# A change to a kernel

A Trainium2 kernel in Tile. Each change is traced through the code before it is run; then its result is given, and at the end why.

## The inputs

From the reference program:

~~~python
D_MODEL = 1024
BATCH = 1
SEQ = 1024
DEPTH = 1
HD = 64
QBLK = 128
A_GROUPS = 3
A_HEADS = 8
A_PATTERNS = ((128, 1), (512, 4), (2048, 16))
A_QKV_W = A_GROUPS * A_HEADS * HD
BRANCH_W = A_HEADS * HD
B_HEADS = 8
B_KV = 2
NSA_CMP_BLK = 32
NSA_CMP_STRIDE = 16
NSA_CMP_HIDDEN = 256
NSA_SEL_BLK = 64
NSA_N_SEL = 16
NSA_WINDOW = 512
C_HEADS = 8
C_KV = 2
C_WINDOW = 128
N_BRANCH = 3
DEEPNORM_ALPHA = (2 * DEPTH) ** 0.25
DEEPNORM_BETA = (8 * DEPTH) ** -0.25
LN_EPS = 1e-5
NEG = -1e30
FORCE_SCORE = 1e4
ATTN_SCALE = HD ** -0.5
IN_WIDTHS = (A_QKV_W, A_QKV_W, A_QKV_W, BRANCH_W,
             B_HEADS * HD, B_KV * HD, B_KV * HD, B_KV * HD, B_KV * HD, B_KV * HD, B_KV * HD,
             BRANCH_W, B_HEADS * 3,
             C_HEADS * HD, C_KV * HD, C_KV * HD, BRANCH_W,
             N_BRANCH * D_MODEL)
IN_COLS = sum(IN_WIDTHS)
kernel_name = "hybrid_dilated_nsa_swa_gated_deepnorm"
_drawn_inputs = setup_inputs
def setup_inputs(seed: int = 0) -> dict:
    key = jax.random.key(seed)
    ks = jax.random.split(key, 11)
    x = jax.random.normal(ks[0], (BATCH, SEQ, D_MODEL), jnp.float32)
    w_in = jax.random.normal(ks[1], (DEPTH, D_MODEL, IN_COLS), jnp.float32) * D_MODEL ** -0.5
    b_in = 0.02 * jax.random.normal(ks[2], (DEPTH, IN_COLS), jnp.float32)
    w_cmp1 = jax.random.normal(ks[3], (DEPTH, 2, NSA_CMP_BLK * HD, NSA_CMP_HIDDEN), jnp.float32) * (NSA_CMP_BLK * HD) ** -0.5
    w_cmp2 = jax.random.normal(ks[4], (DEPTH, 2, NSA_CMP_HIDDEN, HD), jnp.float32) * NSA_CMP_HIDDEN ** -0.5
    cmp_pos = 0.02 * jax.random.normal(ks[5], (DEPTH, 2, NSA_CMP_BLK, HD), jnp.float32)
    sinks = 0.5 * jax.random.normal(ks[6], (DEPTH, C_HEADS), jnp.float32)
    w_branch = jax.random.normal(ks[7], (DEPTH, N_BRANCH, BRANCH_W, D_MODEL), jnp.float32) * (BRANCH_W ** -0.5 * DEEPNORM_BETA)
    w_out = jax.random.normal(ks[8], (DEPTH, D_MODEL, D_MODEL), jnp.float32) * (D_MODEL ** -0.5 * DEEPNORM_BETA)
    ln_g = 1.0 + 0.02 * jax.random.normal(ks[9], (DEPTH, D_MODEL), jnp.float32)
    ln_b = 0.02 * jax.random.normal(ks[10], (DEPTH, D_MODEL), jnp.float32)
    return {"x": x, "w_in": w_in, "b_in": b_in, "w_cmp1": w_cmp1, "w_cmp2": w_cmp2,
            "cmp_pos": cmp_pos, "sinks": sinks, "w_branch": w_branch, "w_out": w_out,
            "ln_g": ln_g, "ln_b": ln_b}
def setup_inputs(seed=0):
    import zlib
    import numpy as np
    out = dict(_drawn_inputs(seed))
    spreads = {}
    factors = {'b_in': 8.0, 'cmp_pos': 64.0, 'sinks': 23.617, 'ln_g': 8.107, 'ln_b': 8.315}
    for name, (base, spread) in spreads.items():
        noise = np.random.default_rng([zlib.crc32(name.encode()), seed]).standard_normal(out[name].shape)
        drawn = base * np.exp(spread * noise) if base else spread * noise
        out[name] = __import__('jax').numpy.asarray(drawn.astype(out[name].dtype))
    for name, factor in factors.items():
        out[name] = (out[name] * factor).astype(out[name].dtype)
    return out
~~~

## The kernel

This version passes the check below. Parts that the changes do not touch are left out, as marked.

~~~python
from contextlib import ExitStack
import numpy as np
import concourse.bass as bass
import concourse.tile as tile
from concourse import mybir
from concourse._compat import with_exitstack
F32 = mybir.dt.float32
F32R = mybir.dt.float32r
AF = mybir.ActivationFunctionType
OP = mybir.AluOpType
PSUM = bass.MemoryType.PSUM
P = 128
S = 1024
D = 1024
KT = 8
NB = 8
BIG = 1.0e30
INIT = 3.0e38
ALPHA = 2.0 ** 0.25
EPS = 1e-5
SEL_W, CMP_W = 1024, 120
TILES = {}
# ... lines 23 to 31 left out
    TILES[_x] = _n
# ... lines 33 to 35 left out
        TILES[_x, _p] = _n
# ... lines 37 to 41 left out
NT = _n
# ... lines 43 to 46 left out
    at = dict(zip(names, np.concatenate([[0], np.cumsum(w)[:-1]])))
    cols = np.zeros((NT, P), np.int64)
    i = np.arange(P)
    for key, n in TILES.items():
        if isinstance(key, str):
            cols[n] = at[key] + i
        elif key[0] in ("aq", "ak", "av"):
# ... lines 54 to 82 left out
    rows = (p >= 31).astype(f)
    return np.concatenate([ident, rows, sel, far, cmp_, g1, g2, g0, c], axis=1)
C_ID, C_ROW, C_SEL = 0, 128, 129
C_A = C_SEL + SEL_W + P + CMP_W
C_C = C_A + 768
B_STRIP = SEL_W + P + CMP_W
NG, NH, NE, NPS = 23, 36, 4, 4
LAG_MID, LAG_BACK = 3.5, 2.0
NWOP = 9
C1, C2 = 2, 4
AHEAD, AHEAD_LAST, Y_FIRST = 2, 2, "b"
A_BR = dict(by_tile=1, wide=True)
C_BR = dict(by_tile=1)
NPR = 3
C_FIRST, B_FIRST = (2, 0), (5, 3)
A_FILL = {(0, 0): 1, (0, 2): 2, (0, 3): 3, (0, 4): 3, (0, 5): 1, (0, 6): 1, (0, 7): 1, (3, 5): 1, (3, 7): 1}
T_FILL = ((0, 1), (1, 1), (1, 1), (1, 2))
ORDER = {"c": ((0, 1, 2, 3), (4, 5, 6, 7)), "b": ((0, 1, 2, 3), (6, 7, 4, 5))}
@with_exitstack
def trunk(ctx: ExitStack, tc: tile.TileContext, xt, x, w, wg, bt, bv, bg, w1, w2, pos, sinks, wbr, wout,
          lng, lnb, const, out):
    nc = tc.nc
    a_slope = [float(2.0 ** (-8.0 * (i + 1) / 24)) for i in range(24)]
    b_slope = [float(2.0 ** -(i + 1)) for i in range(8)]
    cpool = ctx.enter_context(tc.tile_pool(name="cpool", bufs=1))
    dpsum = tc.tile_pool(name="psum", bufs=8, space=PSUM)
    psum = dpsum.__enter__()
    dram = ctx.enter_context(tc.tile_pool(name="dram", bufs=1, space=bass.MemoryType.DRAM))
    ident = cpool.tile([P, P], F32, name="ident")
    btile = cpool.tile([P, NT], F32, name="btile")
    sink = cpool.tile([P, 8], F32, name="sink")
    nsink = cpool.tile([P, 8], F32, name="nsink")
    gts = cpool.tile([P, 8, 24], F32, name="gts")
    rowm = cpool.tile([P, 1], F32, name="rowm")
    ydram, ystored = {}, {}
    hdram = {}
    def load(dst, src):
        nc.sync.dma_start(out=dst, in_=src)
    def store(dst, src):
        nc.sync.dma_start(out=dst, in_=src)
    free = {"act": 0.0, "dve": 0.0, "pool": 0.0, "now": 0.0}
    def busy(e, us):
        free[e] = max(free[e], free["now"]) + us
    def pick(**us):
        e = min(us, key=lambda k: max(free[k], free["now"]) + us[k])
        busy(e, us[e])
        return e
    def width(ap):
        return int(np.prod(ap.shape[1:])) / 1000.0
    def evac_copy(o, i):
        n = width(i)
        if pick(act=0.05 + 0.84 * n, dve=0.07 + 1.04 * n) == "act":
            nc.scalar.copy(o, i)
        else:
            nc.vector.tensor_copy(o, i)
    def high(o, i):
        n = width(i)
        if pick(act=0.1 + 0.84 * n, dve=0.07 + 0.53 * n) == "act":
            nc.scalar.copy(o, i)
        else:
            nc.vector.tensor_copy(o, i)
    def combine(op, o, a, b):
        n = width(a)
        e = nc.gpsimd if pick(dve=0.07 + 1.04 * n, pool=0.1 + 2.2 * n) == "pool" else nc.vector
        e.tensor_tensor(o, a, b, op=op)
    def split(o_hi, o_lo, i):
        high(o_hi, i)
        combine(OP.subtract, o_lo, i, o_hi.bitcast(F32))
    def mm3(ps, hi, lo, mh, ml, first, last):
        n = len(mh)
        for k in range(n):
            h, l = hi[:, k * P:(k + 1) * P], lo[:, k * P:(k + 1) * P]
            nc.tensor.matmul(ps, h, mh[k], start=(first and k == 0), stop=False, skip_group_check=True)
            nc.tensor.matmul(ps, h, ml[k], start=False, stop=False, skip_group_check=True)
            nc.tensor.matmul(ps, l, mh[k], start=False, stop=(last and k == n - 1), skip_group_check=True)
    XOPS = ("b11", "t4", "b22", "t3", "b21", "t2", "t1")
    dpool = tc.tile_pool(name="dpool", bufs=2)
    dp = dpool.__enter__()
    xh, xl = {}, {}
    for o in XOPS:
        xh[o] = [dp.tile([P, 512], F32R, name=f"xh_{o}{j}", bufs=1) for j in range(4)]
        xl[o] = [dp.tile([P, 512], F32R, name=f"xl_{o}{j}", bufs=1) for j in range(4)]
    pairs = [(("mg", 0, 0), ("mg", 0, 1)), (("mg", 0, 2), ("mg", 0, 3)), (("cq", 0), ("cq", 1)), (("cq", 2), ("cq", 3)), ("ck", "cv")]
    for p in (0, 2):
        for g in range(3):
            pairs += [((t, p, g), (t, p + 1, g)) for t in ("aq", "ak")]
# ... lines 169 to 172 left out
    for b in range(3):
        pairs += [(("mg", b, d), ("mg", b, d + 1)) for d in range(0, 8, 2) if b or d > 2]
    order = pairs[::-1]
    def weights(n1, n2):
        return dp.tile([P, 2, 1024], F32, tag="raw", name=f"w{n1}", bufs=2), n1, n2
    def wsplit(v, o, n, hi, lo, e):
        both = dp.tile([P, 2, 512], F32R, tag="wop", name=f"{o}_{n}", bufs=NWOP)
        hi[o], lo[o] = both[:, 0], both[:, 1]
        nc.scalar.copy(hi[o], v)
        e.tensor_sub(lo[o], v, hi[o].bitcast(F32))
    def w_sums(v, raw, e):
        v["a11"], v["a12"], v["a22"] = raw[:, 0, :512], raw[:, 0, 512:], raw[:, 1, 512:]
        e.tensor_add(v["s1"], raw[:, 1, :512], v["a22"])
        e.tensor_sub(v["s2"], v["s1"], v["a11"])
        e.tensor_sub(v["s4"], v["a12"], v["s2"])
        e.tensor_sub(v["s3"], v["a11"], raw[:, 1, :512])
    def xsplit(o, j, v):
        nc.scalar.copy(xh[o][j], v)
        nc.vector.tensor_sub(xl[o][j], v, xh[o][j].bitcast(F32))
    def two(tag, name, bufs):
        t_ = dp.tile([P, 2, 512], F32, tag=tag, name=name, bufs=bufs)
        return t_[:, 0], t_[:, 1]
    wgt = dp.tile([P, 4 * KT, 32], F32, tag="tm", name="wgt", bufs=3)[:, :KT]
    load(wgt, wg)
    gp = psum.tile([P, NB, 24], F32, tag="ps", name="gp")
    early = []
    def start_pair(k1, k2):
        raw, n1, n2 = weights(TILES[k1], TILES[k2])
        load(raw[:, 0], w[n1])
        u = {"raw": raw, "hi": {}, "lo": {}, "done": 0}
        u["ps"] = [psum.tile([P, 512], F32, tag="ps", name=f"de{n1}_{i}") for i in range(2)]
        for i, o in enumerate(("a11", "a12")):
            wsplit(raw[:, 0, i * 512:(i + 1) * 512], o, n1, u["hi"], u["lo"], nc.vector)
        early.append(u)
    ts = []
    def tsplits():
        j, v = ts.pop(0)
        for o in ("t2", "t1", "t3", "t4"):
            xsplit(o, j, v[o])
    for j in range(4):
        r = []
        for i in range(2):
            if 2 * j + i < 5:
                t_ = dp.tile([P, S], F32, tag="out", name=f"xr{i}{j}", bufs=5)
                load(t_, xt[j + 4 * i])
                r.append((t_[:, :512], t_[:, 512:]))
            else:
                t_ = dp.tile([P, 2, 512], F32, tag="wop", name=f"xr{i}{j}", bufs=NWOP)
# ... lines 221 to 234 left out
        nc.vector.tensor_sub(v["t1"], r[0][1], v["b11"])
        nc.vector.tensor_sub(v["t2"], v["b22"], v["t1"])
        nc.vector.tensor_sub(v["t3"], v["b22"], r[0][1])
        nc.vector.tensor_sub(v["t4"], v["b21"], v["t2"])
# ... lines 239 to 249 left out
        if j == 3:
            load(btile, bt)
            for i, (u, (k1, k2)) in enumerate(zip(early, order)):
# ... lines 253 to 256 left out
                u["ps"].append(psum.tile([P, 512], F32, tag="ps", name=f"de{TILES[k1]}_2"))
# ... lines 258 to 260 left out
    def small_setup():
        load(ident, const[:, C_ID:C_ID + P])
        load(rowm, const[:, C_ROW:C_ROW + 1])
        load(sink, sinks.to_broadcast([P, 8]))
        nc.vector.tensor_scalar(nsink, sink, -1.0, None, op0=OP.mult)
    def gates_b():
        bgb = dp.tile([P, 24], F32, tag="sel2", name="bgb", bufs=1)
        load(bgb, bg.to_broadcast([P, 24]))
        nc.vector.tensor_tensor(gts, gp, bgb[:, None, :].to_broadcast([P, 8, 24]), op=OP.add)
        nc.scalar.activation(gts, gts, AF.Tanh, scale=0.5)
        nc.vector.tensor_scalar(gts, gts, 0.5, 0.5, op0=OP.mult, op1=OP.add)
        nc.vector.tensor_scalar(gts[:, 0, 0:24:3], gts[:, 0, 0:24:3], rowm, None, op0=OP.mult)
    def stack(key, o):
        hi = [dp.tile([P, S], F32R, tag="out", name="hi", bufs=5) for s in range(2)]
        half_ = [(slice(0, 64), slice(64, 128)), (slice(64, 128), slice(0, 64))]
        if key[0] == "aq":
            def view(t):
                return t.rearrange("p (b i r) -> p b r i", b=8, r=4)
            for t, (a, b) in zip(hi, half_):
                to = t.rearrange("p (b r i) -> p b r i", b=8, r=4)
                nc.scalar.copy(to[a], view(o)[a])
                nc.vector.tensor_sub(to[b], view(o)[a], to[a].bitcast(F32))
            return hi
        if key[0] in ("bq", "cq"):
            for s, (t, (a, b)) in enumerate(zip(hi, half_)):
                c = -0.125 / b_slope[key[1] + 4 * s]
                nc.scalar.mul(t[a], o[a], c)
                nc.vector.scalar_tensor_tensor(t[b], o[a], c, t[a].bitcast(F32), op0=OP.mult, op1=OP.subtract)
            return hi
        lo = [o.bitcast(F32R), dp.tile([P, S], F32R, tag="out", name="lo", bufs=5)]
        for s in range(2):
            nc.scalar.copy(hi[s][half_[s][0]], o[half_[s][0]])
        for s in (1, 0):
            a, b = half_[s]
            nc.vector.tensor_copy(hi[s][b], hi[s][a].bitcast(F32))
            nc.vector.tensor_sub(lo[s][a], o[a], hi[s][a].bitcast(F32))
            nc.vector.tensor_copy(lo[s][b], lo[s][a].bitcast(F32))
        return hi + lo
    def early_sums(u, k1, c1):
        n1 = TILES[k1]
        u["c1"] = c1
        nc.scalar.copy(u["c1"], u["ps"][0])
        u["o1"] = dp.tile([P, S], F32, tag="out", name=f"o{n1}", bufs=5)
        nc.vector.scalar_tensor_tensor(u["o1"][:, :512], u["ps"][1], btile[:, n1:n1 + 1], u["c1"],
                                       op0=OP.add, op1=OP.add)
    def dense_pair(k1, k2, queue, u):
        n1, n2 = TILES[k1], TILES[k2]
        if u:
            raw, hi, lo = u["raw"], u["hi"], u["lo"]
        else:
            raw, hi, lo = weights(n1, n2)[0], {}, {}
            load(raw[:, 0], w[n1])
            load(raw[:, 1], w[n2])
        if k1[0] == "aq":
            nc.vector.tensor_scalar(raw, raw, -0.125, None, op0=OP.mult)
            b1, b2 = btq[:, n1:n1 + 1], btq[:, n2:n2 + 1]
        else:
            b1, b2 = btile[:, n1:n1 + 1], btile[:, n2:n2 + 1]
        v = u["v"] if u else dict(zip(("s1", "s2", "s3", "s4"), two("st", f"s12_{n1}", 2) + two("st", f"s34_{n1}", 2)))
        def split(o):
            wsplit(v[o], o, n1, hi, lo, nc.vector if u is early[0] else nc.gpsimd)
        if not u:
            v["a11"] = raw[:, 0, :512]
            split("a11")
            w_sums(v, raw, nc.vector)
        for o in ("s2", "s1", "s3", "a22") if u else ("s2", "s1", "a12", "s3", "s4", "a22"):
            split(o)
        ps = [u and i == 0 or psum.tile([P, 512], F32, tag="ps", name=f"dn{n1}_{i}") for i in range(5)]
        tm = dict(zip(("c1", "c5", "c2", "c3"), two("tm", f"c15{n1}", 3) + two("tm", f"c23{n1}", 3)))
        def prod(i, a, b, first, last):
            mm3(ps[i], hi[a], lo[a], xh[b], xl[b], first, last)
        o1 = u["o1"] if u else dp.tile([P, S], F32, tag="out", name=f"o{n1}", bufs=5)
        o2 = dp.tile([P, S], F32, tag="out", name=f"o{n2}", bufs=5)
        def half(o, h, key, src):
            r = fold(key)
            if r > 1:
                return (o.rearrange("p (r c) -> p c r", r=r)[:, h * 512 // r:(h + 1) * 512 // r],
                        src.rearrange("p (c r) -> p c r", r=r))
            return o[:, h * 512:(h + 1) * 512], src
        c1 = tm["c1"]
        if u:
            c1 = u["c1"]
# ... lines 343 to 355 left out
        if u:
            d = half(o1, 1, k1, ps[2])[0]
            nc.vector.tensor_add(d, d, half(o1, 1, k1, ps[2])[1])
        else:
            prod(0, "a12", "b21", False, True)
            d, e = half(o1, 0, k1, ps[0])
            nc.scalar.activation(d, e, AF.Identity, bias=b1, scale=1.0)
        prod(3, "s3", "t3", True, True)
        nc.vector.tensor_add(tm["c3"], ps[3], tm["c2"])
        d, e = half(o2, 1, k2, tm["c3"])
        nc.gpsimd.tensor_add(d, e, half(o2, 1, k2, tm["c5"])[1])
        if not u:
            prod(2, "s4", "b22", False, True)
            d, e = half(o1, 1, k1, ps[2])
            nc.vector.scalar_tensor_tensor(d, e, b1, half(o1, 1, k1, tm["c2"])[1], op0=OP.add, op1=OP.add)
        prod(4, "a22", "t4", True, True)
        d, e = half(o2, 0, k2, ps[4])
        nc.vector.scalar_tensor_tensor(d, e, b2, half(o2, 0, k2, tm["c3"])[1], op0=OP.add, op1=OP.add)
        for k, o in ((k1, o1), (k2, o2)):
            if k[0] in ("bq", "cq") or k in ("bsk", "bwk", "ck") or k[0] in ("aq", "ak") and k[2] == 0:
                parts = stack(k, o)
                hdram[k] = [dram.tile([P, S], F32, name=f"h{TILES[k]}_{i}") for i in range(len(parts))]
                for t_, h_ in zip(hdram[k], parts):
                    queue.dma_start(out=t_, in_=h_.bitcast(F32))
                continue
            if k in ("bsv", "bwv", "cv"):
                turning.append((k, o))
                continue
            if k[0] == "mg":
                nc.scalar.activation(o, o, AF.Tanh, scale=0.5)
            elif k[0] in ("ag", "bg", "cg"):
                t_ = dp.tile([P, S], F32, tag="out", name="gt", bufs=5)
                nc.scalar.activation(t_, o, AF.Tanh, scale=0.5)
                nc.vector.scalar_tensor_tensor(t_, t_, 1.0, o, op0=OP.add, op1=OP.mult)
                o = t_
            hdram[k] = dram.tile([P, S], F32, name=f"h{TILES[k]}")
            queue.dma_start(out=hdram[k], in_=o)
    def dense_values(g):
        ns = [TILES["av", p, g] for p in range(4)]
        raws = [weights(n, n)[0] for n in ns[::2]]
        for i, n in enumerate(ns):
            load(raws[i // 2][:, i % 2], w[n])
        bias = dp.tile([P, 2, 512], F32, tag="out", name=f"vb{g}", bufs=5)
        load(bias[:, 0], bv[g:g + 1].to_broadcast([P, 512]))
        nc.gpsimd.tensor_sub(bias[:, 1, :256], bias[:, 0, :256], bias[:, 0, 256:])
        b1, b2, b12 = [t_[:, None, :].to_broadcast([P, 2, 256]) for t_ in (
            bias[:, 0, :256], bias[:, 0, 256:], bias[:, 1, :256])]
        def big(tag, o, bufs, dt=F32):
            return dp.tile([P, 2, 512], dt, tag=tag, name=f"v{o}{g}", bufs=bufs)
        v = {"a11": raws[0][:, :, :512], "a12": raws[0][:, :, 512:], "a22": raws[1][:, :, 512:]}
        a21 = raws[1][:, :, :512]
        hi, lo = {}, {}
        def split(o):
            hi[o], lo[o] = big("wop", f"h{o}", NWOP, F32R), big("wop", f"l{o}", NWOP, F32R)
            nc.scalar.copy(hi[o], v[o])
            nc.gpsimd.tensor_sub(lo[o], v[o], hi[o].bitcast(F32))
        def prod(ps, a, b, first, last):
            for t_ in range(4):
                at = slice(t_ * P, t_ * P + P)
                to = ps[t_ // 2][:, t_ % 2 * 256:t_ % 2 * 256 + 256].rearrange("p (q d) -> p q d", q=2)
                for k in range(4):
                    c = slice(k * P, k * P + P)
                    for i, (x_, w_) in enumerate(((xh, hi), (xh, lo), (xl, hi))):
                        nc.tensor.matmul(to, x_[b][k][:, at], w_[a][:, :, c],
                                         start=(first and t_ % 2 == k == i == 0), stop=(last and k == 3 and i == 2),
                                         skip_group_check=True)
        def banks(i):
            return [psum.tile([P, 512], F32, tag="ps", name=f"vn{g}_{i}{j}") for j in range(2)]
        def flat(t_):
            return [t_[:, j].rearrange("p (t q) -> p t q", t=2) for j in range(2)]
        def block(t_):
            t_ = t_.rearrange("p q (t d) -> p t q d", t=4)
            return [t_[:, 2 * j:2 * j + 2] for j in range(2)]
        def four(t_):
            return [x_.rearrange("p t (q d) -> p t q d", q=2) for x_ in t_]
        def bank(ps):
            return [x_.rearrange("p (t q) -> p t q", t=2) for x_ in ps]
        def leave(m, c, t_):
            for q in range(2):
                k = "av", 2 * m + q, g
                if k not in hdram:
                    hdram[k] = dram.tile([S, P], F32, name=f"h{TILES[k]}")
                store(hdram[k][c * 512:(c + 1) * 512].rearrange("(t p) d -> p t d", p=P),
                      t_[:, q].rearrange("p (t d) -> p t d", d=P))
# ... lines 440 to 453 left out
        c12, c3 = big("tm", "c12", 3), big("tm", "c3", 3)
# ... lines 455 to 487 left out
        p4 = banks(4)
        prod(p4, "a22", "t4", True, True)
        o20 = big("out", "o20", 5)
        for o, i, c in zip(block(o20), four(bank(p4)), four(flat(c3))):
            nc.vector.tensor_add(o, i, c)
        leave(1, 0, o20)
    def fold(key):
        if key in ("bck", "bcv"):
            return 2
        return 4 if key[0] in ("aq", "ak") and key[2] > 0 else 1
    turning = []
    def to_tokens(k, vt):
        v = dp.tile([P, 8, P], F32, tag="out", name="vt", bufs=5)
        for h in range(2):
            tp = psum.tile([P, 4, P], F32, tag="ps", name="tv")
            for j in range(4):
                nc.tensor.transpose(tp[:, j], vt[:, (4 * h + j) * P:(4 * h + j + 1) * P], ident)
            evac_copy(v[:, 4 * h:4 * h + 4], tp)
        hdram[k] = dram.tile([P, S], F32, name=f"h{TILES[k]}")
        store(hdram[k], v.rearrange("p a b -> p (a b)"))
    small_setup()
    gates_b()
    kc = [cpool.tile([P, 64], F32R, name=f"kc{i}") for i in range(4)]
    vc = cpool.tile([P, 2, 64], F32, name="vc")
    nc.gpsimd.memset(vc, 0.0)
    btq = cpool.tile([P, NT], F32, name="btq")
    nc.vector.tensor_scalar(btq, btile, -0.125, None, op0=OP.mult)
    tsplits()
    c1 = two("tm", "c1", 3)
    for u, (k1, k2) in zip(early, order):
        early_sums(u, k1, c1[0])
        c1 = c1[1:]
    for i, (k1, k2) in enumerate(order):
# ... lines 521 to 527 left out
    def pool(name, **kw):
        pools[name] = tc.tile_pool(name=name, reuse_waits="tile", **kw)
        return pools[name].__enter__()
    def close(name):
        pools.pop(name).__exit__(None, None, None)
    psum = pool("apsum", bufs=2, space=PSUM)
    ap = pool("ab", bufs=2)
    def slot(name, dt=F32, shape=(P, 1024)):
        return ap.tile(list(shape), dt, tag="g", name=name, bufs=NG)
    def hslot(name, dt=F32, shape=(P, 512)):
        return ap.tile(list(shape), dt, tag="h", name=name, bufs=NH)
    def etile(n, name, i):
        return ap.tile([P, n], F32, tag=f"e{i}", name=name, bufs=NE)
    def small(n, tag):
        return ap.tile([P, n], F32, tag=tag, name=tag, bufs=8)
    def ps_s(shape, name):
        return psum.tile(shape, F32, tag="s", name=name, bufs=NPS)
    def ps_t(shape, name):
        return psum.tile(shape, F32, tag="tr", name=name, bufs=NPR)
    def ps_v(name):
        return psum.tile([P, 4, P], F32, tag="pv", name=name, bufs=8 - NPS - NPR)
    waiting = {"mid": [], "back": []}
    def drain(stage, left):
        q = waiting[stage]
        while q and sum(u[0] for u in q[1:]) >= left:
            u = q.pop(0)
            u[1 if stage == "mid" else 2]()
            if stage == "mid":
                waiting["back"].append(u)
                drain("back", LAG_BACK)
    def unit(us, front, mid, back):
        free["now"] += us
        front()
        waiting["mid"].append([us, mid, back])
        drain("mid", LAG_MID)
    def flush(n=0):
        while waiting["mid"] or waiting["back"]:
            q = waiting["mid" if waiting["mid"] else "back"]
            u = q.pop(0)
            if q is waiting["mid"]:
                u[1]()
                waiting["back"].append(u)
            else:
                u[2]()
            filled(n)
    def softmin(e, ps, strip, init, m, scale=1.0):
        busy("dve", 0.08 + 1.04 * width(e))
        nc.vector.tensor_tensor_reduce(e, ps, strip, scale, init, OP.add, OP.min, m)
    def expo(e, m, den):
        busy("act", 0.28 + 0.84 * width(e))
        nc.scalar.activation(e, e, AF.Exp, bias=m, scale=-1.0, accum_out=den)
    def scale_by(e, c):
        n = width(e)
        if pick(dve=0.13 + 0.53 * n, act=0.19 + 0.84 * n) == "dve":
            nc.vector.tensor_scalar(e, e, c, None, op0=OP.mult)
        else:
            nc.scalar.activation(e, e, AF.Copy, scale=c)
    def gated(key, pv, gate, cols, view=lambda t: t):
        n = cols.stop - cols.start
        h, c = divmod(cols.start, 512)
        y = hslot("y", shape=(P, n))
        busy("dve", 0.07 + 1.04 * n / 1000)
        nc.vector.tensor_mul(view(y), pv, view(gate))
        if (key, h) not in ydram:
            ydram[key, h] = dram.tile([P, 512], F32, name="y_%s%d_%d" % (*key, h))
        nc.gpsimd.dma_start(out=ydram[key, h][:, c:c + n], in_=y)
        ystored[key, h] = ystored.get((key, h), 0) + n
    def fetch_values(p, g):
        t, h = slot(f"av{p}{g}", shape=(P, 8, P)), hdram["av", p, g]
        if g:
            load(t.rearrange("p (c r) d -> p c (r d)", c=2), h.rearrange("(c p r) d -> p c (r d)", c=2, r=4))
        else:
            load(t, h.rearrange("(j p) d -> p j d", p=P))
        return t
    def fetch(key, t):
        load(t if len(t.shape) == 2 else t.rearrange("p a b -> p (a b)"), hdram[key])
        return t
    def branch_steps(br, out_tile, halves=(0, 1), ahead=AHEAD, wide=False, by_tile=0):
        bi = "abc".index(br)
        yh, yl, ws, wt = {}, {}, {}, {}
        def prepare_y(h, d):
            for p in range(4) if d == 0 else ():
                yr = hslot(f"yr{br}{p}")
                assert ystored[(br, p), h] == 512
                load(yr, ydram[(br, p), h])
                if wide:
                    both = slot(f"y{br}{p}", F32R, shape=(P, 2, 512))
                    yh[h, p], yl[h, p] = both[:, 0], both[:, 1]
                else:
                    yh[h, p], yl[h, p] = hslot(f"yh{br}{p}", F32R), hslot(f"yl{br}{p}", F32R)
                split(yh[h, p], yl[h, p], yr)
        def prepare(*hds):
            for part in (prepare_y, prepare_w) if br in Y_FIRST else (prepare_w, prepare_y):
                for h, d in hds:
                    part(h, d)
        def prepare_w(h, d):
            if h == halves[0] or not by_tile:
                raw = hslot(f"wr{br}{d}")
                ws[d] = hslot(f"wh{br}{d}", F32R), hslot(f"wl{br}{d}", F32R)
                load(raw, wbr[bi, d])
                split(*ws[d], raw)
            hi, lo = ws[d]
            th = hslot(f"th{br}{d}")
            load(th, hdram["mg", bi, d][:, h * 512:(h + 1) * 512])
            before = None
            if br != "a":
                before = hslot(f"ma{br}{d}")
                load(before, mdram[h, d])
            wt[h, d] = hi, lo, th, before
        def step(h, d):
            hi, lo, th, before = wt.pop((h, d))
            ps = psum.tile([P, 512], F32, tag="s", name="dbr", bufs=NPS)
            mm3(ps, hi, lo, [yh[h, p] for p in range(4)], [yl[h, p] for p in range(4)], True, True)
            m = hslot(f"m{br}{d}")
            busy("dve", 0.6)
            nc.vector.scalar_tensor_tensor(m, th, 1.0, ps, op0=OP.add, op1=OP.mult)
            if before is not None:
                combine(OP.add, m, m, before)
            out_tile(h, d, m)
        todo = [(h, d) for h in halves for d in range(8)]
        if by_tile:
            todo.sort(key=lambda hd: (hd[1] // by_tile, hd))
        return [(0, lambda: prepare(*todo[:ahead]))] + [
            (2.6, lambda i=i, hd=hd: (prepare(*todo[i + ahead:i + ahead + 1]), step(*hd))) for i, hd in enumerate(todo)]
    mdram = {}
    def spill(h, d, m):
        mdram[h, d] = dram.tile([P, 512], F32, name=f"m_{h}{d}")
        store(mdram[h, d], m)
    fill = []
    def filled(n=1):
        for _ in range(n):
            if fill:
                us, step = fill.pop(0)
                step()
                free["now"] += us
                for q in waiting.values():
                    if q:
                        q[-1][0] += us
    def compress_steps(which):
        w1s, d = {}, {}
        def tmp(name):
            return hslot(f"{name}{which}")
        def loads():
            h = hdram["bck" if which == 0 else "bcv"]
            d["k2"] = slot(f"k2{which}", shape=(P, 2, 512))
            for o in range(2):
                load(d["k2"][64 * o:64 * o + 64], h[:, 512 * o:512 * o + 512].rearrange("(s p) c -> p s c", s=2))
            d["pt"] = ap.tile([P, 16], F32, tag="pos", name=f"pos{which}", bufs=2)
            load(d["pt"], pos[which])
            for c in range(4):
                chunk(c)
        def chunk(c):
            w1s[c] = hslot(f"w1_{which}{c}", shape=(P, 2, 256))
            load(w1s[c], w1[which, c])
        def first(c):
            if c == 0:
                d["ph"] = ps_s([P, 256], f"ph{which}")
            if c + 4 < 8:
                chunk(c + 4)
            st = hslot("cst", shape=(P, 2, 126))
            for j in range(2):
                o = 2 * c + j
                i, to = d["k2"][:, :, o:o + 8 * 62 + 1:8], st[:, j].rearrange("p (s n) -> p s n", s=2)
                if pick(act=0.35, dve=0.25) == "act":
                    nc.scalar.activation(to, i, AF.Identity, bias=d["pt"][:, o:o + 1], scale=1.0)
                else:
                    nc.vector.tensor_scalar(to, i, d["pt"][:, o:o + 1], None, op0=OP.add)
            for j in range(2):
                nc.tensor.matmul(d["ph"][:126], st[:, j, :126], w1s[c][:, j], start=(c == 0 and j == 0),
                                 stop=(c == 7 and j == 1))
        def gelu():
            x1, x2, th = [tmp(n)[:126, :256] for n in ("cx", "cx2", "cth")]
            nc.scalar.copy(x1, d["ph"][:126])
            nc.vector.tensor_mul(x2, x1, x1)
            nc.vector.tensor_scalar(x2, x2, 0.044715, 1.0, op0=OP.mult, op1=OP.add)
            nc.vector.tensor_mul(x2, x2, x1)
            nc.scalar.activation(th, x2, AF.Tanh, scale=float(np.sqrt(2.0 / np.pi)))
            nc.vector.scalar_tensor_tensor(x1, th, 1.0, x1, op0=OP.add, op1=OP.mult)
            d["x1"] = x1
            d["wt"] = tmp("cw2")[:, :128].rearrange("p (a b) -> p a b", a=2)
            load(d["wt"], w2[which])
        def turn():
            tp = ps_t([P, 2, 126], "xtp")
            for c in range(2):
                nc.tensor.transpose(tp[:, c], d["x1"][:, c * P:(c + 1) * P], ident[:126, :126])
            d["hT"] = tmp("chT")[:, :252].rearrange("p (a b) -> p a b", a=2)
            nc.vector.tensor_copy(d["hT"], tp)
# ... lines 715 to 729 left out
        def second_v():
            hT, wt = d["hT"], d["wt"]
            po = ps_t([P, 2, 64], "pvc")
            for s in range(2):
                for c in range(2):
                    nc.tensor.matmul(po[64:127, s], hT[:, c, 63 * s:63 * s + 63], wt[:, c],
                                     start=(c == 0 and s == 0), stop=(c == 1), skip_group_check=True)
            nc.vector.tensor_scalar(vc[64:127], po[64:127], 0.5, None, op0=OP.mult)
        return [(0, loads)] + [(1.0, lambda c=c: first(c)) for c in range(8)] + [
            (0, gelu), (0.3, turn), (0.3, second_v if which else second_k)]
    def a_load(p):
        t = {g: [fetch((x, p, g), slot(f"{x}{p}{g}")) for x in ("aq", "ak")] for g in (1, 2)}
        t[0] = [a_near(p, 0)]
        for g in range(3):
            t[g].append(fetch_values(p, g))
        return t
    def a_near(p, h):
        ts = [hslot(f"a0_{p}{h}{i}") for i in range(6)]
        for t, src in zip(ts, hdram["aq", p, 0] + hdram["ak", p, 0]):
            load(t, src[:, h * 512:(h + 1) * 512])
        return [t.bitcast(F32R) for t in ts]
    def a_attention(p, t):
        strips = []
        for s in range(2):
            st = slot(f"ast{p}{s}", shape=(P, 768))
            h = 2 * p + s
            for i, g in enumerate((1, 2, 0)):
                nc.vector.tensor_scalar(st[:, 256 * i:256 * i + 256],
                                        con_a[:, 256 * i:256 * i + 256],
                                        a_slope[8 * g + h], None, op0=OP.mult)
            strips.append(st)
        u_, st = fetch(("ag", p), slot(f"ag{p}")), {}
        for b in range(NB):
            if b == 2:
                t[0].insert(1, a_near(p, 1))
            unit(1.6 + 0.1 * b, *a_unit(p, b, t, strips, u_, st))
            filled(A_FILL.get((p, b), 0))
    def a_unit(p, b, t, strips, gate, st):
        v0, (q1, k1, v1), (q2, k2, v2) = t[0][-1], t[1], t[2]
        v1, v2 = [v.rearrange("p (c r) d -> p r c d", r=4) for v in (v1, v2)]
# ... lines 770 to 831 left out
        def back():
# ... lines 833 to 843 left out
            for r in range(4):
                for i, v in enumerate((v1, v2)):
                    for c in range(nch):
                        for s in range(2):
                            nc.tensor.matmul(
                                pvn[64 * s:64 * s + 64, r], v[:, r, c, 64 * s:64 * s + 64],
                                u["pt"][s][i][:, :, c, 32 * r:32 * r + 32], start=False,
                                stop=(r == 3 and i == 1 and c == nch - 1), skip_group_check=True)
            cols = slice(512 * gb, 512 * gb + 512)
            gated(("a", p), pvn.rearrange("p r b i -> p b r i"), gate[:, cols], cols,
                  lambda t: t.rearrange("p (b i r) -> p b r i", b=4, r=4))
        return front, mid, back
    def stacked(key, s, h):
        t = hslot(f"{key[0]}{key[1]}{s}{h}")
        load(t, hdram[key][s][:, h * 512:(h + 1) * 512])
        return t.bitcast(F32R)
    def keys(key, first=None):
        n = 64 if first else 0
        ts = [slot(f"{key}{i}", shape=(P, 1024 + n)) for i in range(4)]
        for i, t in enumerate(ts):
            load(t[:, n:n + 1024], hdram[key][i])
            if first:
                nc.vector.tensor_copy(t[:, :n].bitcast(F32R), first[i])
        return [t.bitcast(F32R) for t in ts]
    def values(key):
        return fetch(key, slot(key, shape=(P, 8, P)))
    def scores(pss, qs, ks, b, c0, n):
        bl = slice(b % 4 * P, b % 4 * P + P)
        for s in range(2):
            for i in range(2):
                nc.tensor.matmul(pss[s], qs[s][:, bl], ks[2 * i + s][:, c0:c0 + n], start=(i == 0), stop=(i == 1))
    def halves(br, us, unit_of, first):
        for h in range(2):
            if (br, h) == ("b", 1):
                fill.extend(first_b)
            for pp in range(2):
                ps = (2 * pp, 2 * pp + 1)
                qs, gates = {}, {}
                for p in ps:
                    qs[p] = [stacked((br + "q", p), 0, h)]
                    gates[p] = hslot(f"{br}g{p}{h}")
                    qs[p].append(stacked((br + "q", p), 1, h))
                for p in ps:
                    load(gates[p], hdram[br + "g", p][:, h * 512:(h + 1) * 512])
                state = {}
                for j, b in enumerate(ORDER[br][h]):
                    for p in ps:
                        n, i = 16, 8 * pp + 2 * j + p % 2
                        if br == "c":
                            n, i = 32, 16 * h + i
                        if i >= first[h]:
                            filled(-(-len(fill) // (n - i)))
                        unit(us(b), *unit_of(p, b, qs[p], gates, state))
    def turned(state, b, s, c, w):
        g = c // w
        if (b, s, g) not in state:
            state[b, s, g] = (slot if w == 4 else hslot)("pt", shape=(P, w, 2, P))
        return state[b, s, g]
# ... lines 902 to 964 left out
        def mid():
            nfar = (near + far) // P
            for s in range(2):
                e1, e2 = u["e1"][s], u["e2"][s]
                units = [(e1, j * P) for j in range(b + 1)] + [(e2, j * P) for j in range(nfar)] + [(e2, tot - P)]
                for u0 in range(0, len(units), 4):
                    us = units[u0:u0 + 4]
                    tp = ps_t([P, 4, P], "btp")
                    for j, (e, k) in enumerate(us):
                        nc.tensor.transpose(tp[:, j], e[:, k:k + P], ident)
                    evac_copy(turned(state, b, s, u0, 4)[:, :len(us), p % 2], tp[:, :len(us)])
        def back():
            vs = [vse[:, j] for j in range(b + 1)]
            vs += [vwi[:, b + 1 - near // P + j] for j in range(near // P)]
            vs += [vwi[:, b - 4]] if far else []
            vs = [[v[:, :64], v[:, 64:]] for v in vs] + [[vc[:, 0], vc[:, 1]]]
            products(state, b, p, vs, 4, "b", gates)
# ... lines 982 to 1000 left out
        def mid():
            tp = ps_t([P, 2, 2, P], "ctp")
            for s in range(2):
                for j in range(nk):
                    nc.tensor.transpose(tp[:, s, j], u["e"][s][:, j * P:(j + 1) * P], ident)
            for s in range(2):
                evac_copy(turned(state, b, s, 0, 2)[:, :nk, p % 2], tp[:, s, :nk])
        def back():
            vs = [vcc[:, b + 1 - nk + j] for j in range(nk)]
            products(state, b, p, [[v[:, :64], v[:, 64:]] for v in vs], 2, "c", gates)
        return front, mid, back
    wo, ms = {}, {}
    def split_fixed(hi, lo, t):
        nc.scalar.copy(hi, t)
        nc.vector.tensor_sub(lo, t, hi.bitcast(F32))
    def out_weights(i):
        for k in range(KT):
            w, both = hslot(f"wo{k}{i}"), slot(f"wos{k}{i}", F32R, shape=(P, 2, 512))
            load(w, wout[k][:, i * 512:(i + 1) * 512])
            wo[k, i] = both[:, 0], both[:, 1]
            split_fixed(*wo[k, i], w)
            if i == 0:
                m = hslot(f"m{k}")
                load(m, mdram[0, k])
                ms[0, k] = hslot(f"mh0{k}", F32R), hslot(f"ml0{k}", F32R)
                split_fixed(*ms[0, k], m)
    def merged(h, d, m):
        ms[h, d] = hslot(f"mh{h}{d}", F32R), hslot(f"ml{h}{d}", F32R)
        split(*ms[h, d], m)
    late = []
    def block_out(b, n=(0, 0)):
        h, cm = b // 4, slice(b % 4 * P, b % 4 * P + P)
        c = slice(b * P, (b + 1) * P)
        cols = [slice(i * 512, (i + 1) * 512) for i in range(2)]
        xr, sq = etile(1024, f"xres{b}", 0), etile(1024, f"sq{b}", 0)
        load(xr, x[c, :])
        nc.scalar.mul(xr, xr, ALPHA)
        sm = small(12, "ln")
        sum0, sum1, shift, half_, q0, q1, mean, d, e, v, r, f = [sm[:, i:i + 1] for i in range(12)]
        for i, ch in enumerate(cols):
            ps = ps_s([P, 512], "do")
            for k in range(KT):
                (mh, ml), (hi, lo) = ms[h, k], wo[k, i]
                nc.tensor.matmul(ps, mh[:, cm], hi, start=(k == 0), stop=False)
                nc.tensor.matmul(ps, mh[:, cm], lo, start=False, stop=False)
                nc.tensor.matmul(ps, ml[:, cm], hi, start=False, stop=(k == KT - 1))
            nc.vector.scalar_tensor_tensor(xr[:, ch], ps, 0.25, xr[:, ch], op0=OP.mult, op1=OP.add,
                                           accum_out=(sum0, sum1)[i])
            if i == 0:
                nc.vector.tensor_scalar(shift, sum0, -2.0 / D, None, op0=OP.mult)
                nc.vector.tensor_scalar(half_, sum0, -1.0 / D, None, op0=OP.mult)
            nc.scalar.activation(sq[:, ch], xr[:, ch], AF.Square, bias=shift, scale=1.0, accum_out=(q0, q1)[i])
            if i == 0:
                nc.vector.tensor_scalar(e, q0, 0.25 / D, 0.25 * EPS, op0=OP.mult, op1=OP.add)
            filled(n[i])
        nc.vector.scalar_tensor_tensor(mean, sum1, -1.0 / D, half_, op0=OP.mult, op1=OP.add)
        nc.vector.tensor_sub(d, mean, shift)
        nc.vector.scalar_tensor_tensor(d, d, -0.25, d, op0=OP.mult, op1=OP.mult)
        nc.vector.tensor_add(e, e, d)
        nc.vector.scalar_tensor_tensor(v, q1, 0.25 / D, e, op0=OP.mult, op1=OP.add)
        nc.scalar.activation(r, v, AF.Sqrt)
        for ch in cols:
            nc.vector.scalar_tensor_tensor(sq[:, ch], xr[:, ch], mean, gb[:, ch], op0=OP.add, op1=OP.mult)
        nc.vector.reciprocal(f, r)
        nc.vector.scalar_tensor_tensor(f, v, f, r, op0=OP.mult, op1=OP.add)
        nc.vector.reciprocal(f, f)
        for ch in cols if b == NB - 1 else [slice(0, D)]:
            nc.vector.scalar_tensor_tensor(sq[:, ch], sq[:, ch], f, bb[:, ch], op0=OP.mult, op1=OP.add)
            late.append((out[c, ch], sq[:, ch]))
    def leave(n=0):
        while len(late) > n:
            store(*late.pop(0))
    con_a = slot("con_a", shape=(P, 768))
    load(con_a, const[:, C_A:C_A + 768])
    t = a_load(0)
    fill += compress_steps(0) + compress_steps(1)
    a_attention(0, t)
    con_c = ap.tile([P, 256], F32, name="con_c", bufs=1)
    load(con_c, const[:, C_C:C_C + 256])
    con_f = ap.tile([P, P + CMP_W], F32, name="con_f", bufs=1)
    load(con_f, const[:, C_SEL + SEL_W:C_SEL + B_STRIP])
    for p in range(1, 4):
        if p == 3:
            *fill[:], turn, second = fill
            first_a = branch_steps("a", spill, **A_BR)
            fill += first_a[:C1] + [turn] + first_a[C1:C2] + [second] + first_a[C2:]
        a_attention(p, a_load(p))
    kc_, vcc = keys("ck"), values("cv")
    halves("c", lambda b: 0.9, c_unit, C_FIRST)
    con_b = slot("con_b")
    load(con_b, const[:, C_SEL:C_SEL + SEL_W])
    kse, kwi = keys("bsk", kc), keys("bwk")
    vse, vwi = values("bsv"), values("bwv")
    fill += branch_steps("c", spill, **C_BR)
    first_b, last_b = branch_steps("b", spill, (0,)), branch_steps("b", merged, (1,), AHEAD_LAST, True)
    halves("b", lambda b: 0.7 + 0.35 * 2 * (min(b + 1, 5) + b + 1), b_unit, B_FIRST)
    filled(99)
    out_weights(0)
    flush()
    out_weights(1)
    gb, bb = slot("lng"), slot("lnb")
    load(gb, lng.to_broadcast([P, D]))
    load(bb, lnb.to_broadcast([P, D]))
    fill += last_b
    for b in range(4):
        block_out(b, T_FILL[b])
    filled(99)
    leave(1)
    for b in range(4, 8):
        block_out(b)
        leave(0 if b == 7 else 1)
    close("ab")
    close("apsum")
def build(arrays):
    import concourse.bacc as bacc
    nc = bacc.Bacc("TRN2", target_bir_lowering=False, num_devices=1)
    args = [nc.dram_tensor(f"in_{n}", a.shape, mybir.dt.from_np(a.dtype), kind="ExternalInput").ap()
            for n, a in arrays.items()]
    out = nc.dram_tensor("out_0", (S, D), F32, kind="ExternalOutput").ap()
    with tile.TileContext(nc, schedule_with_timeline_sim=True) as tc:
        trunk(tc, *args, out)
    return nc
# ... lines 1123 to 1149 left out
def kernel(**inputs):
    from concourse.bass_utils import run_bass_kernel_spmd
    arrays = layout(inputs)
    nc = build(arrays)
    r = run_bass_kernel_spmd(nc, [{f"in_{n}": a for n, a in arrays.items()}], core_ids=[0])
    return np.asarray(r.results[0]["out_0"]).reshape(1, S, D)
~~~

## The check

Each version is built for the chip and then run in the instruction-level simulator with its race detector on. The run must end, and the outputs must be finite and agree with the reference within bounds. A version can fail by a data race, a semaphore race, a deadlock, NaN or inf, wrong values, a read of memory that it has not written, or a refusal by the build. The simulator fills memory that was never written with NaN and refuses most reads of bytes that still belong to an earlier tile. Tile gives a tile its slot at its first write; tiles of one tag take their slots in the order in which the code first writes them, while other ready work may be reordered; a deadlock over slots is found when the kernel is built.

## Change 1, to the kernel above

~~~diff
--- before.py
+++ after.py
@@ -86,7 +86,7 @@
 C_A = C_SEL + SEL_W + P + CMP_W
 C_C = C_A + 768
 B_STRIP = SEL_W + P + CMP_W
-NG, NH, NE, NPS = 23, 36, 4, 4
+NG, NH, NE, NPS = 20, 36, 4, 4
 LAG_MID, LAG_BACK = 3.5, 2.0
 NWOP = 9
 C1, C2 = 2, 4
@@ -95,7 +95,9 @@
 C_BR = dict(by_tile=1)
 NPR = 3
 C_FIRST, B_FIRST = (2, 0), (5, 3)
-A_FILL = {(0, 0): 1, (0, 2): 2, (0, 3): 3, (0, 4): 3, (0, 5): 1, (0, 6): 1, (0, 7): 1, (3, 5): 1, (3, 7): 1}
+A_FILL = {(0, 0): 3, (0, 1): 1, (0, 2): 2, (0, 3): 3, (0, 4): 3, (0, 5): 1, (0, 6): 1, (0, 7): 2, }
+A_FILL.update({(1 + i // 8, i % 8): 1 for i in range(14)})
+NFIRST = 3
 T_FILL = ((0, 1), (1, 1), (1, 1), (1, 2))
 ORDER = {"c": ((0, 1, 2, 3), (4, 5, 6, 7)), "b": ((0, 1, 2, 3), (6, 7, 4, 5))}
 @with_exitstack
@@ -155,10 +157,14 @@
             nc.tensor.matmul(ps, h, mh[k], start=(first and k == 0), stop=False, skip_group_check=True)
             nc.tensor.matmul(ps, h, ml[k], start=False, stop=False, skip_group_check=True)
             nc.tensor.matmul(ps, l, mh[k], start=False, stop=(last and k == n - 1), skip_group_check=True)
-    XOPS = ("b11", "t4", "b22", "t3", "b21", "t2", "t1")
+    XOPS = ("b11", "b22", "t3", "b21", "t2", "t1")
+    kept = tc.tile_pool(name="kept", bufs=1, side="right")
+    kpool = kept.__enter__()
     dpool = tc.tile_pool(name="dpool", bufs=2)
     dp = dpool.__enter__()
     xh, xl = {}, {}
+    xh["t4"] = [kpool.tile([P, 512], F32R, name=f"xh_t4{j}", bufs=1) for j in range(4)]
+    xl["t4"] = [kpool.tile([P, 512], F32R, name=f"xl_t4{j}", bufs=1) for j in range(4)]
     for o in XOPS:
         xh[o] = [dp.tile([P, 512], F32R, name=f"xh_{o}{j}", bufs=1) for j in range(4)]
         xl[o] = [dp.tile([P, 512], F32R, name=f"xl_{o}{j}", bufs=1) for j in range(4)]
@@ -323,8 +329,14 @@
             v["a11"] = raw[:, 0, :512]
             split("a11")
             w_sums(v, raw, nc.vector)
+        put_off = not u and (k1[0] == "mg" or k1[0] in ("bg", "cg"))
         for o in ("s2", "s1", "s3", "a22") if u else ("s2", "s1", "a12", "s3", "s4", "a22"):
-            split(o)
+            if o != "a22" or not put_off:
+                split(o)
+            elif (k1, k2) in order[-2:]:
+                ready[k2] = [kstrip(f"l{x}{n2}", 512, F32R) for x in "hl"]
+                nc.scalar.copy(ready[k2][0], v["a22"])
+                nc.gpsimd.tensor_sub(ready[k2][1], v["a22"], ready[k2][0].bitcast(F32))
         ps = [u and i == 0 or psum.tile([P, 512], F32, tag="ps", name=f"dn{n1}_{i}") for i in range(5)]
         tm = dict(zip(("c1", "c5", "c2", "c3"), two("tm", f"c15{n1}", 3) + two("tm", f"c23{n1}", 3)))
         def prod(i, a, b, first, last):
@@ -368,9 +380,13 @@
             prod(2, "s4", "b22", False, True)
             d, e = half(o1, 1, k1, ps[2])
             nc.vector.scalar_tensor_tensor(d, e, b1, half(o1, 1, k1, tm["c2"])[1], op0=OP.add, op1=OP.add)
-        prod(4, "a22", "t4", True, True)
-        d, e = half(o2, 0, k2, ps[4])
-        nc.vector.scalar_tensor_tensor(d, e, b2, half(o2, 0, k2, tm["c3"])[1], op0=OP.add, op1=OP.add)
+        if put_off:
+            later[k2] = dram.tile([P, 512], F32, name=f"l{n2}")
+            queue.dma_start(out=later[k2], in_=tm["c3"])
+        else:
+            prod(4, "a22", "t4", True, True)
+            d, e = half(o2, 0, k2, ps[4])
+            nc.vector.scalar_tensor_tensor(d, e, b2, half(o2, 0, k2, tm["c3"])[1], op0=OP.add, op1=OP.add)
         for k, o in ((k1, o1), (k2, o2)):
             if k[0] in ("bq", "cq") or k in ("bsk", "bwk", "ck") or k[0] in ("aq", "ak") and k[2] == 0:
                 parts = stack(k, o)
@@ -381,15 +397,17 @@
             if k in ("bsv", "bwv", "cv"):
                 turning.append((k, o))
                 continue
+            at = slice(512 if k in later else 0, S)
+            o = o[:, at]
             if k[0] == "mg":
                 nc.scalar.activation(o, o, AF.Tanh, scale=0.5)
             elif k[0] in ("ag", "bg", "cg"):
-                t_ = dp.tile([P, S], F32, tag="out", name="gt", bufs=5)
+                t_ = dp.tile([P, S], F32, tag="out", name="gt", bufs=5)[:, at]
                 nc.scalar.activation(t_, o, AF.Tanh, scale=0.5)
                 nc.vector.scalar_tensor_tensor(t_, t_, 1.0, o, op0=OP.add, op1=OP.mult)
                 o = t_
             hdram[k] = dram.tile([P, S], F32, name=f"h{TILES[k]}")
-            queue.dma_start(out=hdram[k], in_=o)
+            queue.dma_start(out=hdram[k][:, at], in_=o)
     def dense_values(g):
         ns = [TILES["av", p, g] for p in range(4)]
         raws = [weights(n, n)[0] for n in ns[::2]]
@@ -496,6 +514,9 @@
             return 2
         return 4 if key[0] in ("aq", "ak") and key[2] > 0 else 1
     turning = []
+    later, ready = {}, {}
+    def kstrip(name, n, dt=F32):
+        return kpool.tile([P, n], dt, tag="ks", name=name, bufs=4)
     def to_tokens(k, vt):
         v = dp.tile([P, 8, P], F32, tag="out", name="vt", bufs=5)
         for h in range(2):
@@ -663,6 +684,49 @@
                 for q in waiting.values():
                     if q:
                         q[-1][0] += us
+    def late_steps():
+        keys_ = sorted(later, key=lambda k: (k not in ready, k[0] != "mg" or k[1] > 0, k[0] == "mg", k[1:]))
+        parts = {}
+        def prepare(k):
+            n = TILES[k]
+            c = hslot(f"lc{n}")
+            load(c, later[k])
+            if k in ready:
+                parts[k] = *ready[k], c
+                return
+            raw, hi, lo = hslot(f"lr{n}"), hslot(f"lh{n}", F32R), hslot(f"ll{n}", F32R)
+            load(raw, w[n][:, 512:])
+            nc.scalar.copy(hi, raw)
+            busy("act", 0.6)
+            nc.gpsimd.tensor_sub(lo, raw, hi.bitcast(F32))
+            parts[k] = hi, lo, c
+        def step(k):
+            hi, lo, c = parts.pop(k)
+            ps = ps_s([P, 512], "dl")
+            mm3(ps, hi, lo, xh["t4"], xl["t4"], True, True)
+            n = TILES[k]
+            busy("dve", 0.6)
+            busy("act", 0.6)
+            nc.vector.scalar_tensor_tensor(c, ps, btile[:, n:n + 1], c, op0=OP.add, op1=OP.add)
+            t_ = c
+            if k[0] == "mg":
+                nc.scalar.activation(c, c, AF.Tanh, scale=0.5)
+            else:
+                t_ = hslot(f"lt{n}")
+                nc.scalar.activation(t_, c, AF.Tanh, scale=0.5)
+                busy("dve", 0.6)
+                nc.vector.scalar_tensor_tensor(t_, t_, 1.0, c, op0=OP.add, op1=OP.mult)
+            store(hdram[k][:, :512], t_)
+        def both(i):
+            if i + 1 < len(keys_) and i + 1 > len(ready):
+                prepare(keys_[i + 1])
+            step(keys_[i])
+        def begin():
+            for k in keys_[:len(ready)]:
+                prepare(k)
+        steps = [(2.7, lambda i=i: both(i)) for i in range(len(keys_))]
+        n = len(ready)
+        return [(0, begin)] + steps[:n] + [(0, lambda: prepare(keys_[n]))] + steps[n:]
     def compress_steps(which):
         w1s, d = {}, {}
         def tmp(name):
@@ -737,9 +801,10 @@
             nc.vector.tensor_scalar(vc[64:127], po[64:127], 0.5, None, op0=OP.mult)
         return [(0, loads)] + [(1.0, lambda c=c: first(c)) for c in range(8)] + [
             (0, gelu), (0.3, turn), (0.3, second_v if which else second_k)]
-    def a_load(p):
+    def a_load(p, also=lambda: None):
         t = {g: [fetch((x, p, g), slot(f"{x}{p}{g}")) for x in ("aq", "ak")] for g in (1, 2)}
         t[0] = [a_near(p, 0)]
+        also()
         for g in range(3):
             t[g].append(fetch_values(p, g))
         return t
@@ -751,7 +816,7 @@
     def a_attention(p, t):
         strips = []
         for s in range(2):
-            st = slot(f"ast{p}{s}", shape=(P, 768))
+            st = kstrip(f"ast{p}{s}", 768) if p else slot(f"ast{p}{s}", shape=(P, 768))
             h = 2 * p + s
             for i, g in enumerate((1, 2, 0)):
                 nc.vector.tensor_scalar(st[:, 256 * i:256 * i + 256],
@@ -859,14 +924,14 @@
         return t.bitcast(F32R)
     def keys(key, first=None):
         n = 64 if first else 0
-        ts = [slot(f"{key}{i}", shape=(P, 1024 + n)) for i in range(4)]
+        ts = [xp.tile([P, 1024 + n], F32, name=f"{key}{i}", bufs=1) if first else slot(f"{key}{i}") for i in range(4)]
         for i, t in enumerate(ts):
             load(t[:, n:n + 1024], hdram[key][i])
             if first:
                 nc.vector.tensor_copy(t[:, :n].bitcast(F32R), first[i])
         return [t.bitcast(F32R) for t in ts]
     def values(key):
-        return fetch(key, slot(key, shape=(P, 8, P)))
+        return fetch(key, slot(key, shape=(P, 8, P)) if key == "cv" else xp.tile([P, 8, P], F32, name=key, bufs=1))
     def scores(pss, qs, ks, b, c0, n):
         bl = slice(b % 4 * P, b % 4 * P + P)
         for s in range(2):
@@ -1073,7 +1138,8 @@
     con_a = slot("con_a", shape=(P, 768))
     load(con_a, const[:, C_A:C_A + 768])
     t = a_load(0)
-    fill += compress_steps(0) + compress_steps(1)
+    late_ = late_steps()
+    fill += late_[:NFIRST] + compress_steps(0) + late_[NFIRST:] + compress_steps(1)
     a_attention(0, t)
     con_c = ap.tile([P, 256], F32, name="con_c", bufs=1)
     load(con_c, const[:, C_C:C_C + 256])
@@ -1085,6 +1151,8 @@
             first_a = branch_steps("a", spill, **A_BR)
             fill += first_a[:C1] + [turn] + first_a[C1:C2] + [second] + first_a[C2:]
         a_attention(p, a_load(p))
+    kept.__exit__(None, None, None)
+    xp = pool("extra", bufs=1, side="right")
     kc_, vcc = keys("ck"), values("cv")
     halves("c", lambda b: 0.9, c_unit, C_FIRST)
     con_b = slot("con_b")
@@ -1109,11 +1177,12 @@
     for b in range(4, 8):
         block_out(b)
         leave(0 if b == 7 else 1)
+    close("extra")
     close("ab")
     close("apsum")
 def build(arrays):
     import concourse.bacc as bacc
-    nc = bacc.Bacc("TRN2", target_bir_lowering=False, num_devices=1)
+    nc = bacc.Bacc("TRN2", target_bir_lowering=False, num_devices=1, dynamic_dma_scratch_size=4096)
     args = [nc.dram_tensor(f"in_{n}", a.shape, mybir.dt.from_np(a.dtype), kind="ExternalInput").ap()
             for n, a in arrays.items()]
     out = nc.dram_tensor("out_0", (S, D), F32, kind="ExternalOutput").ap()
~~~

### Trace

1. The diff in order.
 - `NG` goes from 23 to 20, so tag "g" of pool "ab" has 20 slots.
 - `A_FILL` grows, and `NFIRST = 3` is new.
 - "t4" leaves `XOPS`; its 8 tiles go to a right-side pool "kept".
 - `dense_pair`: for `put_off` pairs the "a22" split and product 4 are dropped, "c3" goes to `later[k2]` in DRAM, and the last two pairs keep their split in tag "ks".
 - The hdram write of a put-off key covers columns 512 to 1023 only.
 - `kstrip`: tag "ks", 4 slots. `late_steps`: product 4 as fill steps on PSUM tag "s".
 - `a_load` gains `also`; the strips of p ≥ 1 move to "ks".
 - `keys` with `first` and `values` other than "cv" move to pool "extra".
 - The fill list, the pool closing and opening, and the DMA scratch (4096) change.

2. Does the dense phase still fit? "t4" only moves, 8 × 2048 = 16384 B. "ks" adds 4 × 768 × 4 = 12288 B. The Trainium skill gives 16 KiB as the scratch carveout; 4096 instead frees 12288 B. Growth equals the freed space exactly, so a fitting old sum still fits if the builder reserves what the argument says.

3. Does the attention phase fit? The old "g" slot was 1088 × 4 = 4352 B because of `kse`; 23 make 100096. Now the largest printed one is 4096; 20 make 81920. "kept" adds 28672. The net growth is 10496 B, below 12288. "extra" holds 4 × 4352 + 2 × 4096 = 25600 B, less than the 28672 that "kept" returns. This fits by differences.

4. Is the postponed product the same arithmetic? The removed form was `ps[4] + b2 + c3` with "a22" = `raw[:, 1, 512:]` = `w[n2][:, 512:]`. The late form uses `w[n][:, 512:]`, `btile[:, n:n + 1]` and `c` loaded from `later[k]`. For mg, bg and cg, `fold` returns 1, so `o[:, :512]` is plain columns. Mg takes one Tanh; the others take tanh plus 1 times the value, as in the dense code. PSUM is read only by `nc.vector`; GpSimd touches only SBUF (`lo, raw, hi`). The values agree.

5. Are the half rows in DRAM written before their first read? The last two pairs of `order` are mg 0 2/3 and mg 0 0/1, so `ready` holds 2 keys and uses all 4 "ks" slots. With the two early mg pairs excluded there are 10 late mg keys. The bg and cg pairing is left out; four tiles each in pairs gives 4 more, 14 in all. `late_steps` then gives 1 + 2 + 1 + 12 = 16 steps, and `compress_steps` gives 12. The fill is 3 + 12 + 13 + 12 = 40.

6. The fills run as follows: p = 0 takes 3+1+2+3+3+1+1+2 = 16, p = 1 takes 8, p = 2 takes 6, together 30. The late steps end at the 28th. The first reader of these halves is `branch_steps("a")`, put into `fill` at p = 3, or the gate loads in `halves("c")`. Both are traced later, so the stores come first. At p = 3 ten steps remain, the last two being turn and second, which matches `*fill[:], turn, second = fill`.

7. Does a "ks" strip of p = 1 wait on something circular? The four "ks" tiles of the ready keys are read by `both(0)` and `both(1)`, run in p = 0 at b = 0. They are released before `ast10` is first written. The strips of p = 2 take the other two slots, those of p = 3 the slots of p = 1, which are read in fronts already traced. No cycle here. `kept.__exit__` stands after the last strip and after the last "t4" product.

8. Do 20 "g" slots carry attention? In p = 0: `con_a` 1, q/k 4, v 3, strips 2, gate 1, `k2` 1, which is 12. `a_unit`, which may take more for its transposed tiles, is partly left out; this stays open. In "b", `con_b` and `kwi` take 5 where 11 were held before, so 15 remain for `turned`, against 12.

9. Do 20 slots carry the tail? The code runs `out_weights(0)`, `flush()`, `out_weights(1)`. Each has `both = hslot(f"wo{k}{i}"), slot(f"wos{k}{i}", ...)` in its pair, so one "g" slot per k; 8 + 8 = 16. Next `gb, bb = slot("lng"), slot("lnb")` takes 2, making 18. The earlier holders (`kwi`, `con_b`, `turned` tiles) are finished by the flush.

10. When are these 18 released? `wo[k, i]` is read in every `block_out(b)` with both i, up to b = 7; `gb` and `bb` are read there too. So none is free before block 7.

11. What is first written in "g" between? `fill += last_b` follows the loads of `gb` and `bb`. `last_b` is `branch_steps("b", merged, (1,), AHEAD_LAST, True)`: the fifth argument is `wide`, so `prepare_y` runs `both = slot(f"y{br}{p}", F32R, ...)` for p = 0 to 3. That takes 4 slots, inside the fills of blocks 0 to 3. The demand is 18 + 4 = 22; at 23 slots there was one to spare, and at 20 the tiles for p = 0 and p = 1 get the last two.

12. Can the tile for p = 2 ever get a slot? It needs the release of a `wos` tile, `gb`, `bb` or the first two y tiles. The y tiles are read by all eight steps, each of whose `mm3` lists `yh[h, p] for p in range(4)`, so the first step waits on p = 2. The `wos`, `gb` and `bb` tiles wait on blocks 4 to 7, which multiply `ms[1, k]`, made by `merged` from those same steps. The circle is closed: y for p = 2, step, `ms[1, 0]`, block 4 to 7, release of `wos`, y for p = 2.

13. Does any hunk lighten this? `keys` with `first` and `values` other than "cv" left "g", but those tiles were dead in the tail anyway; `out_weights`, `lng`, `lnb` and the `slot` in `prepare_y` are untouched. Reordering ready work cannot help, since each link is a data dependence or a held slot.

14. Ranking: the space changes balance, the postponed half agrees in value and order, and the open slot count in `a_unit` is only possible trouble. The tail's demand of 22 slots against 20 holds on every schedule. The forecast is a deadlock over slots of tag "g", found when the kernel is built.

Verdict before the run: it deadlocks (chance of passing: 4 in 100).

### Result

The version deadlocked.

~~~text
DeadlockException: Deadlock detected!
Tile yb2_15277 (needed by I-15278, InstTensorCopy from kernel.py::145) is waiting for a slot of tag 'g' of pool 'ab' (bufs=20); all of that tag's slots are held by lnb_15200, lng_15199, wos00_15006, wos01_15160, wos10_15017, wos11_15165, wos20_15028, wos21_15170, wos30_15039, wos31_15175, wos40_15050, wos41_15180, wos50_15061, wos51_15185, wos60_15072, wos61_15190, wos70_15083, wos71_15195, yb0_15267, yb1_15272.
If the tiles on a line above must be live at the same time, raise bufs= for their tag or give some of them another tag.
  line 1222, in kernel: nc = build(arrays)
  line 1189, in build: with tile.TileContext(nc, schedule_with_timeline_sim=True) as tc:
~~~

## Trying a fix

Steps 9 to 12 found this: `yb2` waits on 20 holders, the sixteen `wos` tiles, `lng`, `lnb`, `yb0` and `yb1`. `NG` = 20 set it off. Two slots are missing; `bsv` and `bwv` in "extra", dead after `flush()`, can supply both without more space.

~~~diff
--- before.py
+++ after.py
@@ -932,5 +932,5 @@
         return [t.bitcast(F32R) for t in ts]
     def values(key):
-        return fetch(key, slot(key, shape=(P, 8, P)) if key == "cv" else xp.tile([P, 8, P], F32, name=key, bufs=1))
+        return fetch(key, slot(key, shape=(P, 8, P)) if key == "cv" else xp.tile([P, 8, P], F32, tag=key, name=key, bufs=1))
     def scores(pss, qs, ks, b, c0, n):
         bl = slice(b % 4 * P, b % 4 * P + P)
@@ -1167,5 +1167,5 @@
     flush()
     out_weights(1)
-    gb, bb = slot("lng"), slot("lnb")
+    gb, bb = [xp.tile([P, D], F32, tag=t_, name=n_, bufs=1) for t_, n_ in (("bsv", "lng"), ("bwv", "lnb"))]
     load(gb, lng.to_broadcast([P, D]))
     load(bb, lnb.to_broadcast([P, D]))
~~~

The tail now asks tag "g" for 16 + 4 = 20 tiles, exactly its 20 slots. `lng` and `lnb` take 4096 B slots whose last readers are traced before `flush()` returns, so no new circle arises and "extra" stays at 25600 B. There is no spare slot, and the deadlock may have hidden a space refusal or trouble with the smaller DMA scratch. Passing is the likelier outcome. Chance of passing: 83 in 100.

The patched version passed the check.

The pass confirms that 20 slots of tag "g" suffice once `lng` and `lnb` use "extra", and that no space refusal was hidden; the patched version was not run on a chip. The patch cures the fault and keeps `NG` at 20. It gives up the spare room: both loads must now wait for the last readers of `bsv` and `bwv`. The `bsk` tiles in "extra" are dead by then and large enough, so they should serve too, but that was not built. The `tag=key` hunk was not tested alone.

## Why change 1 failed

Tiles of one tag share its `bufs` slots, and a wait closes into a circle when every holder's last read depends on the waiting tile. The rule comes from the message; the circle comes from `mm3`, `merged` and `block_out`. Before the change the same tail wanted 22 slots of 23, so one spare slot protected these lines.

On a chip. The build stops while the instructions are being ordered, so no program exists and nothing reaches a chip.

The trace in hindsight. The forecast was right, and by the cause the message gives. Steps 9 to 12 decided it. Step 2 holds in "Growth equals the freed space exactly": the `[P, 512]` tiles share tag "ks" with the 768-wide strips without enlarging it. Step 5 rested on the left-out bg and cg pairing, and step 8 left `a_unit` open; the patched version's pass with 20 slots shows no deadlock there, and its build raised no space refusal.

To carry over. When a change lowers the `bufs` of a shared tag, even where some users moved out, count the tiles live together in every phase, the tail included, and check whether their release depends on the tile that waits.
